# A change to a kernel

A Trainium2 kernel in raw Bass. Each change is traced through the code before it is run; then its result is given, and at the end why.

## The inputs

From the reference program:

~~~python
D_MODEL = 1024
BATCH = 1
SEQ = 128
DEPTH = 2
DEC_BATCH = 1
DEC_SEQ = 128
PAST_LEN = 128
GRID_W = 64
N_MIXERS = 2
N_MLA = (DEPTH + 1) // 2
N_HGRN = DEPTH // 2
N_DENSE = (DEPTH + 1) // 2
N_MOE = DEPTH // 2
N_MOD = 6
EPS = 1e-6
MLA_HEADS = 16
QK_NOPE = 64
QK_ROPE = 32
V_HEAD = 64
Q_LORA = 512
KV_LORA = 256
ROPE_AXIS = QK_ROPE // 2
ROPE_THETA = 10000.0
Q_BLOCK = 128
HG_EXPAND = 128
HG_HEADS = D_MODEL // HG_EXPAND
HG_DK = HG_EXPAND
HG_DV = D_MODEL // HG_HEADS
CHUNK = 16
D_FF = 2816
N_EXPERTS = 8
TOP_K = 2
E_FF = 3584
kernel_name = 'hybrid_mla_hgrn2_diffusion_step'
F32 = jnp.float32
_drawn_inputs = setup_inputs
def setup_inputs(seed: int = 0) -> dict:
    key = jax.random.key(seed)
    ks = iter(jax.random.split(key, 48))
    D = D_MODEL
    def nrm(shape, scale=1.0):
        return jax.random.normal(next(ks), shape, F32) * scale
    def gain(shape):
        return 1.0 + nrm(shape, 0.02)
    return {
        'x_prompt': nrm((BATCH, SEQ, D)),
        'x_sample': nrm((DEC_BATCH, DEC_SEQ, D)),
        'cache_ckv': nrm((DEC_BATCH, N_MLA, PAST_LEN, KV_LORA)),
        'cache_krope': nrm((DEC_BATCH, N_MLA, PAST_LEN, QK_ROPE)),
        'state_hgrn': nrm((DEC_BATCH, N_HGRN, 2, HG_HEADS, HG_DK, HG_DV), 0.5),
        'c': nrm((DEC_BATCH, D)),
        'c_ctx': nrm((D,)),
        'w_ada': nrm((DEPTH, D, N_MOD * D), 0.5 * D ** -0.5),
        'b_ada': nrm((DEPTH, N_MOD * D), 0.02),
        'norm_mix': gain((DEPTH, D)),
        'norm_ffn': gain((DEPTH, D)),
        'mla_w_dq': nrm((N_MLA, D, Q_LORA), D ** -0.5),
        'mla_q_norm': gain((N_MLA, Q_LORA)),
        'mla_w_uq': nrm((N_MLA, Q_LORA, MLA_HEADS, QK_NOPE + QK_ROPE), Q_LORA ** -0.5),
        'mla_w_dkv': nrm((N_MLA, D, KV_LORA + QK_ROPE), D ** -0.5),
        'mla_kv_norm': gain((N_MLA, KV_LORA)),
        'mla_w_uk': nrm((N_MLA, KV_LORA, MLA_HEADS, QK_NOPE), KV_LORA ** -0.5),
        'mla_w_uv': nrm((N_MLA, KV_LORA, MLA_HEADS, V_HEAD), KV_LORA ** -0.5),
        'mla_w_o': nrm((N_MLA, MLA_HEADS, V_HEAD, D), (MLA_HEADS * V_HEAD) ** -0.5),
        'hg_w_q': nrm((N_HGRN, D, D), D ** -0.5),
        'hg_w_f': nrm((N_HGRN, 2, D, D), D ** -0.5),
        'hg_w_i': nrm((N_HGRN, D, D), D ** -0.5),
        'hg_w_g': nrm((N_HGRN, D, D), D ** -0.5),
        'hg_lb_logits': nrm((N_HGRN, 2, D)),
        'hg_o_norm': gain((N_HGRN, HG_DV)),
        'hg_w_o': nrm((N_HGRN, D, D), D ** -0.5),
        'ffn_w1': nrm((N_DENSE, D, D_FF), D ** -0.5),
        'ffn_w3': nrm((N_DENSE, D, D_FF), D ** -0.5),
        'ffn_w2': nrm((N_DENSE, D_FF, D), D_FF ** -0.5),
        'moe_router': nrm((N_MOE, D, N_EXPERTS), D ** -0.5),
        'moe_w1': nrm((N_MOE, N_EXPERTS, D, E_FF), D ** -0.5),
        'moe_w3': nrm((N_MOE, N_EXPERTS, D, E_FF), D ** -0.5),
        'moe_w2': nrm((N_MOE, N_EXPERTS, E_FF, D), E_FF ** -0.5),
        'final_norm': gain((D,)),
    }
def setup_inputs(seed=0):
    import zlib
    import numpy as np
    out = dict(_drawn_inputs(seed))
    spreads = {}
    factors = {'cache_krope': 3.223,
     'state_hgrn': 3.553,
     'norm_mix': 2.792,
     'norm_ffn': 4.72,
     'mla_q_norm': 8.0,
     'mla_kv_norm': 3.062,
     'hg_o_norm': 20.589,
     'final_norm': 8.108}
    for name, (base, spread) in spreads.items():
        noise = np.random.default_rng([zlib.crc32(name.encode()), seed]).standard_normal(out[name].shape)
        drawn = base * np.exp(spread * noise) if base else spread * noise
        out[name] = __import__('jax').numpy.asarray(drawn.astype(out[name].dtype))
    for name, factor in factors.items():
        out[name] = (out[name] * factor).astype(out[name].dtype)
    return out
~~~

## The kernel

This version passes the check below. Parts that the changes do not touch are left out, as marked.

~~~python
from contextlib import ExitStack
import numpy as np
import concourse.bass as bass
from concourse import mybir
F32 = mybir.dt.float32
F32R = mybir.dt.float32r
I32 = mybir.dt.int32
U32 = mybir.dt.uint32
ALU = mybir.AluOpType
ACT = mybir.ActivationFunctionType
AX = mybir.AxisListType
P = 128
D = 1024
DC = D // P
G = 2
T = G * P
EPS = 1e-6
N_MOD = 6
SHIFT_MIX, SCALE_MIX, GATE_MIX, SHIFT_FFN, SCALE_FFN, GATE_FFN = range(N_MOD)
MC = N_MOD * DC
HEADS, NOPE, ROPE, VD = 16, 64, 32, 64
# ... lines 22 to 26 left out
ROPE_AXIS = ROPE // 2
THETA = 10000.0
HH, DK = 8, 128
CHUNK = 16
NCH = P // CHUNK
HQ = 4
# ... lines 33 to 36 left out
SLOT = 4096
RING = 7
EFB = 256
EB = E_FF // EFB
PIECE = 2048
NPC = 3 * EB
RAW = 6
PARTS = 6
FAR = 1.0e6
# ... lines 46 to 52 stand in the diff
N_CONST = _at
R_BADA, R_NMIX, R_NFFN = 0, 2 * MC, 2 * MC + 2 * DC
R_QN, R_KVN, R_ON, R_FIN, R_C, R_CCTX = 0, 4, 6, 7, 15, 23
ROWS_B = 31
def constants():
    c = np.zeros((P, N_CONST), np.float32)
    s = np.arange(P)[:, None]
    t = np.arange(P)[None, :]
    same = (s // CHUNK) == (t // CHUNK)
    mid_f = (t // CHUNK) * CHUNK + CHUNK // 2 - 1
    mid_b = (t // CHUNK) * CHUNK + CHUNK // 2
    def put(name, a):
        lo, hi = _CONST[name]
        c[:a.shape[0], lo:hi] = a
    put("ident", np.eye(P))
    put("within_f", (same & (s <= t)) * 1.0 - (same & (s <= mid_f)) * 1.0)
    put("within_b", (same & (s >= t)) * 1.0 - (same & (s >= mid_b)) * 1.0)
    j = np.arange(NCH)[None, :] * CHUNK
    put("mids_f", (s <= j + CHUNK // 2 - 1) * 1.0)
# ... lines 72 to 79 stand in the diff
    half = ROPE_AXIS // 2
    for a in range(2):
        for i in range(half):
            lo = NOPE + a * ROPE_AXIS + i
            rot[lo + half, lo] = -1.0
            rot[lo, lo + half] = 1.0
    put("rot", rot)
    tok = np.arange(P)
    inv = (np.float32(THETA) ** (-np.arange(0, ROPE_AXIS, 2, dtype=np.float32) / np.float32(ROPE_AXIS))).astype(np.float32)
    ar = (tok // GRID_W).astype(np.float32)[:, None] * inv
    ac = (tok % GRID_W).astype(np.float32)[:, None] * inv
    ang = np.concatenate([ar, ar, ac, ac], axis=1).astype(np.float32)
    for name, f in (("cos", np.cos), ("sin", np.sin)):
        lo, hi = _CONST[name]
        c[NOPE:QK, lo:hi] = f(ang).T
    return c
def hybrid_step(nc, a, out):
    with ExitStack() as ctx:
        def sb(name, shape, dt=F32):
            return ctx.enter_context(nc.sbuf_tensor(name, shape, dt))
        def sem(name):
            return ctx.enter_context(nc.semaphore(name))
        ARENA = 17800
        base = -(-nc.sbuf_base // 32) * 32
        pool_floats = sb("pool", [P, RING * SLOT + ARENA])
        ring = pool_floats[:, 0:RING * SLOT].rearrange("p (r n) -> p r n", r=RING)
        arena = pool_floats[:, RING * SLOT:RING * SLOT + ARENA]
# ... lines 107 to 117 left out
        def cut(lo, shape):
            n = int(np.prod(shape))
            assert lo + n <= ARENA, (lo, n)
            v = arena[:, lo:lo + n]
            if len(shape) == 2:
                v = v.rearrange("p (a b) -> p a b", a=shape[0])
            if len(shape) == 3:
                v = v.rearrange("p (a b c) -> p a b c", a=shape[0], b=shape[1])
            return v, lo + n
        x_rows, o = cut(0, (G, D))
# ... lines 128 to 132 left out
        v_tok, o = cut(o, (3, D))
# ... lines 134 to 139 left out
        assert o <= oT_end
# ... lines 141 to 147 left out
        silu_g, o = cut(0, (2, T))
        hid, o = cut(o, (3, T))
        ada_rows_ffn, o = cut(o, (512,))
        ada_rows_mla = hT[:, 0:2, :].rearrange("p a b -> p (a b)")
        l_tok, o = cut(0, (G, 2 * D))
# ... lines 153 to 167 stand in the diff
        def rounded_tensor(name, lo, shape):
            t = nc.alloc_sbuf_tensor_at(name, [P] + list(shape), F32R, offset=base + 4 * lo)
            return t, lo + int(np.prod(shape))
        parts_hi, lo = rounded_tensor("weights_high", RAW * PIECE, (PARTS, PIECE))
        parts_lo, lo = rounded_tensor("weights_low", lo, (PARTS, PIECE))
        heT_hi, lo = rounded_tensor("tokens_high", lo, (DC, P))
        heT_lo, lo = rounded_tensor("tokens_low", lo, (DC, P))
        hidT_hi, lo = rounded_tensor("hidden_high", lo, (2, EFB))
        hidT_lo, lo = rounded_tensor("hidden_low", lo, (2, EFB))
        h_tok, o = cut(lo - RING * SLOT, (G, D))
        y_e, o = cut(o, (D,))
# ... lines 179 to 197 left out
        over = sb("over", [1, 2], I32)
        y_rows = h_tok
        psum = ctx.enter_context(nc.psum_tensor("banks", [P, 8, 512], F32))
        bank = [psum[:, i, :] for i in range(8)]
        def con(name, rows=P):
            lo, hi = _CONST[name]
# ... lines 204 to 217 stand in the diff
        stores = sem("stores_done")
        rowsT = sem("rows_transposed")
        cols_ready = sem("cols_ready")
        cond_ready = sem("cond_ready")
        xt_ready = sem("x_transposed")
# ... lines 223 to 252 left out
        iq_ready, i_taken, q_taken = sem("iq_ready"), sem("i_taken"), sem("rq_taken")
        fr_ready = sem("front_ready")
        gm_done, diff_done = sem("mids_copied"), sem("diff_done")
        eq_done, ek_done, edge_exp, decay_done = (sem("eq_done"), sem("ek_done"), sem("edge_exp"),
                                                  sem("decay_done"))
# ... lines 258 to 266 stand in the diff
        chosen_ready, rank_ready = sem("chosen_ready"), sem("ranks_ready")
        plan_ready = sem("plan_ready")
        sel_ready = sem("selection_ready")
        ga_ready, ga_taken = sem("gather_ready"), sem("gather_taken")
        wt_ready, wt_taken = sem("weightsT_ready"), sem("weightsT_taken")
        piece_landed = [sem(f"piece_landed{i}") for i in range(RAW)]
# ... lines 273 to 286 left out
        def add(name, src):
            assert src.shape[1] * src.shape[2] <= SLOT
            blocks.append((name, src))
        NA = N_MOD * D // 512
# ... lines 291 to 305 left out
        ffn_blocks = [(lo, min(FB, D_FF - lo)) for lo in range(0, D_FF, FB)]
        for b, (lo, n) in enumerate(ffn_blocks):
            add(("w1", b), kmaj(a["ffn_w1"][0], slice(lo, lo + n)))
            add(("w3", b), kmaj(a["ffn_w3"][0], slice(lo, lo + n)))
            add(("w2", b), a["ffn_w2"][0][lo:lo + n, :].rearrange("(k p) n -> p k n", p=P))
            add_ada(1, 2 * b, 2 * b + 2)
        assert 2 * len(ffn_blocks) == NA
# ... lines 313 to 318 left out
        N0 = len(blocks)
        number = {b[0]: n for n, b in enumerate(blocks)}
        def spent(n):
            kind, *at = blocks[n][0]
            if kind == "ada":
                return ada_ready, NA * at[0] + at[1] + 1
            if kind == "f":
                return z_ready, 4 * at[0] + 2 * at[1] + 2
            if kind in ("w1", "w3", "w2"):
                f_end = sum(c for _, c in ffn_blocks[:at[0] + 1]) // P
                return (hid_used if kind == "w2" else gu_ready), f_end
            j = at[0] if at else 0
            return {"dq": (cq_ready, 2), "dkv": (cq_ready, 4), "uq": (uq_ready, 4 * j + 4),
                    "uk": (uk_ready, HEADS), "uv": (uv_ready, 6), "wo": (wo_ready, 2 * j + 2),
                    "i": (iq_ready, 2 * j + 2), "q": (iq_ready, 2 * j + 6), "g": (g_ready, 2 * j + 2),
                    "o": (wo_ready, 2 * j + 6)}[kind]
        AHEAD = 2
        assert NPC % RAW == 0 and NPC % PARTS == 0
        def landings(p):
            return sum(16 if i % 3 == 2 else 32 for i in range(p % RAW, p + 1, RAW))
        TURN_LANDINGS = [sum(16 if i % 3 == 2 else 32 for i in range(r, NPC, RAW)) for r in range(RAW)]
        def count_at(it, each, value):
            return it * each + value
        SHIFT = RING - 1 - (N0 - 1) % RING
        def slot(n, k, cols):
            return ring[:, (n + SHIFT) % RING, 0:k * cols].rearrange("p (k n) -> p k n", k=k)
        def have(pe, name):
            n = number[name]
            pe.wait_ge(landed[n % RING], 16 * (n // RING + 1))
            _, k, cols = blocks[n][1].shape
# ... lines 349 to 360 left out
        def _(sp):
            sp.wait_ge(consts_in, 16)
            sp.wait_ge(rows_in, 16 * 11)
            for n, (name, src) in enumerate(blocks):
                if n >= RING:
                    sp.wait_ge(*spent(n - RING))
                sp.dma_start(slot(n, src.shape[1], src.shape[2]), src).then_inc(landed[n % RING], 16)
            def load_piece(p, e):
                dst = raw[:, p % RAW, :]
                b, part = p % NPC // 3, p % 3
                if part < 2:
                    rows = slice(D // 2 * part, D // 2 * (part + 1))
                    dst = dst.rearrange("p (k w n) -> p k w n", k=DC // 2, w=2)
                    for w, name in enumerate(("moe_w1", "moe_w3")):
                        src = a[name][0, bass.ds(e, 1), rows, EFB * b:EFB * (b + 1)]
                        sp.dma_start(dst[:, :, w, :], src.rearrange("e (k p) n -> p (e k) n", p=P)).then_inc(piece_landed[p % RAW], 16)
                else:
                    src = a["moe_w2"][0, bass.ds(e, 1), EFB * b:EFB * (b + 1), :]
                    sp.dma_start(dst.rearrange("p (k n) -> p k n", k=EFB // P),
                                 src.rearrange("e (k p) n -> p (e k) n", p=P)).then_inc(piece_landed[p % RAW], 16)
            def expert_loads(it, e, e_next):
# ... lines 382 to 393 stand in the diff
                expert_loads(it, it, it + 1)
            expert_loads(NE - 1, NE - 1, 0)
            sp.wait_ge(plan_ready, 1)
            again = sp.value_load(over[0:1, 0:1], min_val=0, max_val=1)
            with sp.If(again > 0):
                with sp.Fori(NE, 2 * NE - 1) as it:
                    expert_loads(it, it - NE, it - (NE - 1))
                expert_loads(2 * NE - 1, NE - 1, 0)
            sp.end_ifs()
            for t in range(G):
# ... lines 404 to 427 stand in the diff
                return pe.matmul(o_, lhsT=l, rhs=r, start=start, stop=stop, skip_group_check=True)
            def chunk_product(dst, w, cols, rhs, kc):
                for k in range(kc):
                    last = mm(dst, w[:, k, cols], rhs[:, k, :], k == 0, k == kc - 1)
                return last
            def norm_sums(i, kc, src):
                pe.wait_ge(nsq, i + 1)
                for k in range(kc):
                    last = mm(bank[7][:, 0:T], ones[:, :], src[:, k, :], k == 0, k == kc - 1)
# ... lines 437 to 439 left out
            pe.transpose(bank[7][:, 0:P], rows_a, ident)
            pe.transpose(bank[7][:, P:P + ROWS_B], rows_b[0:ROWS_B, :], cst[0:ROWS_B, 0:ROWS_B]).then_inc(rowsT, 1)
            for j in range(4):
                for q in range(4):
                    k, g = (4 * j + q) // 2, q % 2
                    last = pe.transpose(bank[j][:, P * q:P * q + P], x_rows[:, g, P * k:P * k + P], ident)
                last.then_inc(xt_ready, 1)
            def ada_products(layer, j):
                w = have(pe, ("ada", layer, j))
                for k in range(DC):
                    q = k % 4
                    last = mm(ada_bank[layer][0][P // 4 * q:P // 4 * q + G, :], cond[:, k, :], w[:, k, :], k < 4, k >= DC - 4)
                last.then_inc(ada_ready, 1)
            def ada_turn(layer, j):
# ... lines 454 to 456 left out
                for m in range(4):
                    last = mm(ada_bank[layer][1][:, P * m:P * m + P], ada_rows(layer, j)[:, P * m:P * m + P], con("pick"), True, True)
# ... lines 459 to 486 left out
            pe.transpose(bank[4][0:QK, 2 * P:3 * P], krope_rows, ident).then_inc(cacheT, 1)
# ... lines 488 to 522 left out
            for j in range(5):
# ... lines 524 to 531 left out
                mm(dst, con("rot", QK), src, True, True).then_inc(rot_ready, 1)
# ... lines 533 to 536 left out
            for i in range(HEADS + 3):
                if i < HEADS:
# ... lines 539 to 546 left out
                    mm(bank[h % 2][:, P:KEYS], qT[0:QK, h, P:T], kT[0:QK, h, P:KEYS], True, True).then_inc(sc_ready, 1)
# ... lines 548 to 608 left out
            for j in range(8):
# ... lines 610 to 615 left out
                for k in range(DC):
                    last = mm(bank[j % 4][:, :], hT[:, k, P * g:P * g + P], w[:, k, :], k == 0, k == DC - 1)
                last.then_inc(z_ready, 1)
            for j in range(4):
# ... lines 620 to 622 left out
                for k in range(DC):
                    last = mm(bank[j][:, :], hT[:, k, P * g:P * g + P], w[:, k, :], k == 0, k == DC - 1)
# ... lines 625 to 632 left out
            def front(b):
                g, hq, n = b // 4, b // 2 % 2, b % 2
                way = "fb"[n]
                if b == 0:
                    pe.wait_ge(q_taken, 4)
                    pe.wait_ge(k_done, 8)
                else:
                    pe.wait_ge(kin_done, b)
                    pe.wait_ge(ek_done, b)
                    pe.wait_ge(gm_done, b)
                    if b <= 4:
                        pe.wait_ge(edge_exp, b)
                for h in range(HQ):
                    cols = slice(D * n + P * (HQ * hq + h), D * n + P * (HQ * hq + h) + P)
                    lo = _CONST["within_" + way][0]
                    mm(bank[h // 2][:, (P + NCH) * (h % 2):(P + NCH) * (h % 2 + 1)], l_tok[:, g, cols],
                       cst[:, lo:lo + P + NCH], True, True)
                    last = pe.transpose(bank[2][:, P * h:P * h + P], k_tok[:, g, cols], ident)
                if g == 0:
# ... lines 652 to 690 stand in the diff
                    c = (2 * j + m) % 4
                    last = chunk_product(bank[j][:, T * m:T * m + T], w, slice(P * c, P * c + P), hT, DC)
                last.then_inc(g_ready, 1)
            pe.wait_ge(nsq, 6)
            pe.wait_ge(g_taken, 4)
            for j in range(4):
                last = mm(bank[j][:, :], ones[:, :], o_sq[:, 2 * j:2 * j + 2, :].rearrange("p a b -> p (a b)"), True, True)
            last.then_inc(nsum, 1)
            pe.wait_ge(o_scaled, 1)
            out_projection(1, [("o", 0), ("o", 1)], rqT)
            norm_sums(6, DC, hT)
            pe.wait_ge(nout, 6)
            for j in range(4):
                g, q = j // 2, j % 2
                for m in range(4):
                    last = pe.transpose(bank[j][:, P * m:P * m + P], hT[:, 4 * q + m, P * g:P * g + P], ident)
                last.then_inc(htT, 1)
            pe.wait_ge(router_in, 16)
            for g in range(G):
                for k in range(DC):
                    last = mm(bank[7][:, NE * g:NE * g + NE], hT[:, k, P * g:P * g + P], router[:, k, :], k == 0, k == DC - 1)
            last.then_inc(lg_ready, 1)
            pe.wait_ge(chosen_ready, 1)
            mm(bank[7][:, 32:40], con("to_end_b"), chosen[:, 0, :], True, True)
            mm(bank[7][:, 40:48], con("to_end_b"), chosen[:, 1, :], True, False)
            mm(bank[7][:, 40:48], ones[:, :], chosen[:, 0, :], False, True)
            mm(bank[7][:, 48:56], ones[:, :], chosen[:, 0, :], True, False)
            mm(bank[7][:, 48:56], ones[:, :], chosen[:, 1, :], False, True).then_inc(rank_ready, 1)
            pe.wait_ge(plan_ready, 1)
            pe.wait_ge(ht_taken, 4)
            def gather(it1):
                pe.wait_ge(sel_ready, it1)
                for half in range(2):
                    for m in range(4):
                        c = 4 * half + m
                        for g in range(G):
                            last = mm(bank[5 + half][:, P * m:P * m + P], h_tok[:, g, P * c:P * c + P], sel[:, g, :], g == 0, g == 1)
                    last.then_inc(ga_ready, 1)
            def products(dst, x, w, start, stop):
                mm(dst, x[0], w[0], start, False)
                mm(dst, x[1], w[0], False, False)
                return mm(dst, x[0], w[1], False, stop)
            def expert(it):
# ... lines 734 to 748 left out
                def down(b):
# ... lines 750 to 752 left out
                    for m in range(2):
                        x = [t[:, b % 2, P * m:P * m + P] for t in (hidT_hi, hidT_lo)]
                        for half in range(2):
                            at = D * m + 512 * half
# ... lines 757 to 805 left out
        def _(act):
# ... lines 807 to 840 left out
            for h2 in range(HEADS // 2):
                act.wait_ge(uq_ready, h2 + 1)
                act.copy(qT[0:QK, 2 * h2:2 * h2 + 2, :], bank[h2 % 4][0:QK, :].rearrange("p (a b) -> p a b", a=2)).then_inc(uq_taken, 1)
                if h2 == 3:
                    root(3)
            for h in range(HEADS):
                act.wait_ge(uk_ready, h + 1)
                act.copy(kT[0:NOPE, h, :], bank[h % 4][0:NOPE, 0:KEYS]).then_inc(uk_taken, 1)
# ... lines 849 to 851 left out
            for i in range(HEADS + 3):
# ... lines 853 to 861 left out
                if 2 <= i < HEADS + 2:
# ... lines 863 to 868 left out
                    act.copy(probT[:, h % 2, :], bank[2 + h % 2][:, 0:KEYS]).then_inc(pt_taken, 1)
                if i >= 3 and (i - 3) % 2:
                    pair = (i - 3) // 2
                    act.wait_ge(ao_ready, 2 * pair + 2)
                    act.copy(oT[:, pair, :], bank[4 + pair % 2][:, 0:T]).then_inc(ao_taken, 1)
# ... lines 874 to 884 left out
            def z_place(tile, j):
                b, g = j // 2, j % 2
                lo = D * (b // 2) + 512 * (b % 2)
                return tile[:, g, lo:lo + 512]
            for j in range(9):
                if j < 8:
# ... lines 891 to 893 left out
                    then(act.activation(lz, lz, ACT.Exp, scale=-1.0))
                    act.activation(lz, lz, ACT.Ln, bias=1.0).then_inc(z_ln, 1)
                if j:
                    act.wait_ge(z_taken, j)
                    kz = z_place(k_tok, j - 1)
                    act.activation(kz, kz, ACT.Exp).then_inc(k_done, 1)
            for j in range(4):
                half, g = j // 2, j % 2
                act.wait_ge(iq_ready, j + 1)
                act.copy(i_tok[:, g, 512 * half:512 * half + 512], bank[j][:, :]).then_inc(i_taken, 1)
            def take_outputs(b):
                g, hq, n = b // 4, b // 2 % 2, b % 2
                act.wait_ge(ro_done, b + 1)
                if n:
# ... lines 908 to 940 stand in the diff
            for j in range(4):
                act.wait_ge(g_ready, j + 1)
                act.activation(sgT[:, 2 * j:2 * j + 2, :], bank[j][:, :].rearrange("p (a b) -> p a b", a=2), ACT.Silu).then_inc(g_taken, 1)
            act.wait_ge(nsum, 6)
            for j in range(4):
                last = act.activation(o_sq[:, 2 * j:2 * j + 2, :], bank[j][:, :].rearrange("p (a b) -> p a b", a=2), ACT.Ln,
                                      bias=eps[:, :], scale=1.0 / DK)
            then(last)
            act.activation(o_sq, o_sq, ACT.Exp, scale=-0.5).then_inc(o_rstd, 1)
            act.wait_ge(x_new, 3)
            act.dma_start(router, a["moe_router"][0].rearrange("(k p) e -> p k e", p=P)).then_inc(router_in, 16)
            def round_piece(it, p):
                act.wait_ge(piece_landed[p % RAW], count_at(it, TURN_LANDINGS[p % RAW], landings(p)))
# ... lines 954 to 959 left out
                act.copy(parts_hi[:, p % PARTS, :], raw[:, p % RAW, :]).then_inc(rounded, 1)
# ... lines 961 to 965 left out
            for j in range(4):
                g, q = j // 2, j % 2
                act.wait_ge(htT, j + 1)
                act.copy(h_tok[:, g, 512 * q:512 * q + 512], bank[j][:, :]).then_inc(ht_taken, 1)
            act.wait_ge(lg_max, 1)
            for g in range(G):
                last = act.activation(pr[:, g, :], lg[:, g, :], ACT.Exp, bias=small[:, g, 1:2], accum_out=small[:, g, 2:3])
            last.then_inc(lg_exp, 1)
            def take_gathered(it1):
                for half in range(2):
                    act.wait_ge(ga_ready, 2 * it1 - 1 + half)
                    act.copy(heT_hi[:, 4 * half:4 * half + 4, :],
                             bank[5 + half].rearrange("p (a b) -> p a b", a=4)).then_inc(he_hi, 1)
            def expert(it):
# ... lines 980 to 984 left out
                def hidden_high(b):
# ... lines 986 to 988 left out
                    act.copy(hidT_hi[:, b % 2, :], bank[4][:, 0:EFB]).then_inc(ehT_hi, 1)
                for b in range(EB):
                    if b:
                        silu(b - 1)
                    for part in range(3):
                        p = AHEAD + 3 * b + part
                        round_piece(it, p)
                        if part == 0:
                            if b:
                                hidden_high(b - 1)
                            else:
                                act.wait_ge(wt_ready, it + 1)
                                act.copy(wselT, bank[4][:, T:2 * T]).then_inc(wt_taken, 1)
# ... lines 1002 to 1005 left out
                for half in range(2):
                    act.copy(y_e[:, 512 * half:512 * half + 512], bank[2 + half]).then_inc(y_taken, 1)
# ... lines 1008 to 1019 left out
            for j in range(8):
                g, q = j // 4, j % 4
                act.wait_ge(yT_ready, j + 1)
                act.copy(y_rows[:, g, 256 * q:256 * q + 256], bank[j % 4][:, 0:256]).then_inc(yT_taken, 1)
        @block.vector
        def _(dve):
# ... lines 1026 to 1047 left out
            def residual(layer, gate, first_bank, ready=None):
                for c in range(DC):
                    if ready is not None and c % 2 == 0:
                        dve.wait_ge(ready[0], ready[1] + c // 2 + 1)
                    for g in range(G):
                        v = xT[:, c, P * g:P * g + P]
                        lo = T * (c % 2) + P * g
# ... lines 1055 to 1057 left out
            def ada_step(layer, s, first, end):
                if s > first:
# ... lines 1060 to 1062 left out
                    dve.tensor_tensor(mod[:, layer, c:c + 4, :],
                                      ada_bank[layer][1].rearrange("p (a b) -> p a b", a=4)[:, :, 0:G],
                                      bias.unsqueeze(2).broadcast_to([P, 4, G]), ALU.add).then_inc(ada_mod, 1)
# ... lines 1066 to 1068 left out
            def gains(layer, which, known):
                scale, row = ((SCALE_MIX, R_NMIX), (SCALE_FFN, R_NFFN))[which]
# ... lines 1071 to 1132 left out
            dve.tensor_copy(kT[NOPE:QK, 1:HEADS, :], kT[NOPE:QK, 0:1, :].broadcast_to([ROPE, HEADS - 1, KEYS])).then_inc(krep, 1)
            for i in range(HEADS + 1):
                if i < HEADS:
# ... lines 1136 to 1139 left out
                    dve.tensor_scalar(sneg[:, h, :], smax[:, h, :], -SCALE, None, ALU.mult).then_inc(neg_ready, 1)
                if i >= 1:
# ... lines 1142 to 1144 left out
                    dve.tensor_scalar(prob[:, h % 2, 0:P], prob[:, h % 2, 0:P], smax[:, h, 0:1], None, ALU.mult)
                    dve.tensor_scalar(prob[:, h % 2, P:KEYS], prob[:, h % 2, P:KEYS], smax[:, h, 1:2], None, ALU.mult).then_inc(prob_ready, 1)
# ... lines 1147 to 1154 left out
            for f in range(D_FF // P):
# ... lines 1156 to 1158 left out
                dve.tensor_tensor(hid[:, f % 3, :], silu_g[:, f % 2, :], bank[f % 2][:, T:2 * T], ALU.mult).then_inc(hid_ready, 1)
# ... lines 1160 to 1168 left out
            modulated_norm(4, 1, 0)
            for j in range(8):
                b, g = j // 2, j % 2
                lo = D * (b // 2) + 512 * (b % 2)
                lz, kz, z = l_tok[:, g, lo:lo + 512], k_tok[:, g, lo:lo + 512], bank[j % 4][:, :]
# ... lines 1174 to 1221 stand in the diff
            dve.scalar_tensor_tensor(rqT, rqT, cols_b[:, R_ON:R_ON + 1], sgT, ALU.mult, ALU.mult).then_inc(o_scaled, 1)
            residual(1, GATE_MIX, 0, (wo_ready, 4))
            dve.wait_ge(x_new, 3)
            modulated_norm(6, 1, 1)
            def split_piece(it, p):
                dve.wait_ge(rounded, count_at(it, NPC, p + 1))
                dve.tensor_tensor(parts_lo[:, p % PARTS, :], raw[:, p % RAW, :], parts_hi[:, p % PARTS, :].bitcast(F32),
                                  ALU.subtract).then_inc(split, 1)
            def tokens_low(it1):
                for half in range(2):
                    dve.wait_ge(he_hi, 2 * it1 - 1 + half)
                    v = slice(4 * half, 4 * half + 4)
                    dve.tensor_tensor(heT_lo[:, v, :], bank[5 + half].rearrange("p (a b) -> p a b", a=4),
                                      heT_hi[:, v, :].bitcast(F32), ALU.subtract).then_inc(he_lo, 1)
# ... lines 1236 to 1240 left out
            dve.tensor_scalar(small[:, :, 1:2], small[:, :, 0:1], -1.0, None, ALU.mult).then_inc(lg_max, 1)
            dve.wait_ge(lg_exp, 1)
            then(dve.reciprocal(small[:, :, 3:4], small[:, :, 2:3]))
            then(dve.tensor_tensor(pr, pr, small[:, :, 3:4].broadcast_to([P, G, NE]), ALU.mult))
# ... lines 1245 to 1250 left out
            then(dve.tensor_tensor(top[:, :, 0:2], top[:, :, 0:2], small[:, :, 5:6].broadcast_to([P, G, 2]), ALU.mult))
            iota = con("iota")
            for g in range(G):
# ... lines 1254 to 1257 left out
                then(dve.tensor_scalar(comb[:, g, :], oh[:, 0, :], top[:, g, 0:1], None, ALU.mult))
                then(dve.scalar_tensor_tensor(comb[:, g, :], oh[:, 1, :], top[:, g, 1:2], comb[:, g, :], ALU.mult, ALU.add))
# ... lines 1260 to 1263 left out
            for g in range(G):
                last = dve.scalar_tensor_tensor(rank_of[:, g, 0:NE], chosen[:, g, :], -FAR,
                                                bank[7][:, 32 + NE * g:32 + NE * g + NE], ALU.mult, ALU.add)
# ... lines 1267 to 1280 left out
            def expert(it):
                def hidden(b):
# ... lines 1283 to 1285 left out
                    dve.tensor_tensor(e_hid[:, b % 2, :], e_silu[:, b % 2, :], bank[b % 2][:, EFB:2 * EFB], ALU.mult).then_inc(ehid, 1)
                def hidden_low(b):
                    dve.wait_ge(ehT_hi, count_at(it, EB, b + 1))
                    dve.tensor_tensor(hidT_lo[:, b % 2, :], bank[4][:, 0:EFB], hidT_hi[:, b % 2, :].bitcast(F32),
                                      ALU.subtract).then_inc(ehT_lo, 1)
# ... lines 1291 to 1352 left out
~~~

## The check

Each version is built for the chip and then run in the instruction-level simulator with its race detector on. The run must end, and the outputs must be finite and agree with the reference within bounds. A version can fail by a data race, a semaphore race, a deadlock, NaN or inf, wrong values, a read of memory that it has not written, or a refusal by the build. The simulator fills memory that was never written with NaN and refuses most reads of bytes that still belong to an earlier tile.

## Change 1, to the kernel above

~~~diff
--- before.py
+++ after.py
@@ -46,7 +46,7 @@
 _CONST = {}
 _at = 0
 for _name, _n in (("ident", P), ("within_f", P), ("mids_f", NCH), ("within_b", P), ("mids_b", NCH),
-                  ("to_end_f", P), ("to_end_b", P), ("mask_f", P), ("mask_b", P), ("pick", P),
+                  ("to_end_f", P), ("to_end_b", P), ("mask_f", 2 * P), ("mask_b", 2 * P), ("pick", P),
                   ("iota", P), ("rot", QK), ("cos", P), ("sin", P)):
     _CONST[_name] = (_at, _at + _n)
     _at += _n
@@ -72,8 +72,10 @@
     put("mids_b", (s >= j + CHUNK // 2) * 1.0)
     put("to_end_f", (s > t) * 1.0)
     put("to_end_b", (s < t) * 1.0)
-    put("mask_f", (s <= t) * 1.0)
-    put("mask_b", (s >= t) * 1.0)
+    key = np.arange(2 * P)[None, :] % P
+    query = CHUNK * (NCH // 2 * (np.arange(2 * P)[None, :] // P) + s // 32) + s % 32
+    put("mask_f", (s % 32 < CHUNK) * (key <= query) * 1.0)
+    put("mask_b", (s % 32 < CHUNK) * (key >= query) * 1.0)
     put("pick", (s % (P // 4) == t) * (t < G) * 1.0)
     put("iota", np.broadcast_to(t, (P, P)))
     rot = np.zeros((QK, QK))
@@ -153,15 +155,24 @@
         k_tok, o = cut(o, (G, 2 * D))
         i_tok, o = cut(o, (G, D))
         rqT, o = cut(o, (HH, T))
-        q_in, o = cut(o, (HQ, P))
-        k_in, o = cut(o, (HQ, P))
-        edge, o = cut(o, (HQ, P))
+        state, o = cut(o, (2, HQ * P))
         attn, o = cut(o, (2, HQ * P))
-        state, o = cut(o, (HQ, P))
-        k_out, o = cut(o, (2, NCH * P))
-        gm, o = cut(o, (HQ, NCH))
-        gm_exp, o = cut(o, (HQ, NCH))
-        decay, o = cut(o, (HQ, NCH * NCH))
+        masked, o = cut(o, (2, HQ, 2 * P))
+        gm_exp, o = cut(o, (2, HQ * NCH))
+        loan = pool_floats[:, 0:3 * SLOT]
+        lo = 0
+        def borrow(shape):
+            nonlocal lo
+            v = loan[:, lo:lo + int(np.prod(shape))].rearrange("p (a b) -> p a b", a=shape[0])
+            lo += int(np.prod(shape))
+            assert lo <= 3 * SLOT
+            return v
+        q_in = borrow((2, HQ * P + CHUNK))
+        k_in = borrow((2, HQ * P))
+        edge = borrow((2, HQ * P))
+        gm = borrow((2, HQ * NCH))
+        decay = borrow((2, HQ * NCH * NCH))
+        k_out = borrow((HQ, NCH * P))
         sgT, _ = cut(0, (DC, T))
         o_sq, _ = cut(G * 2 * D, (DC, T))
         raw = nc.alloc_sbuf_tensor_at("pieces", [P, RAW, PIECE], F32, offset=base)
@@ -204,14 +215,16 @@
             return cst[0:rows, lo:hi]
         ident = con("ident")
         sums4 = psum[:, 0:2, 0:2 * (P + NCH)].rearrange("p a (b n) -> p a b n", b=2)
-        def pairs(v):
-            return v.rearrange("p (a b) n -> p a b n", a=2)
+        def pairs(v, n):
+            return v.rearrange("p (a b n) -> p a b n", a=2, n=n)
+        def heads(v):
+            return v.rearrange("p (a b) -> p a b", a=HQ)
         landed = [sem(f"weights_landed{i}") for i in range(RING)]
         rows_in = sem("rows_in")
         consts_in = sem("consts_in")
         cache_in = sem("cache_in")
         router_in = sem("router_in")
-        state_in = sem("state_in")
+        state_in = [sem(f"state_in{i}") for i in range(2)]
         sets = sem("memsets_done")
         dve_chain = sem("dve_chain")
         act_chain = sem("act_chain")
@@ -258,9 +271,9 @@
         qin_done, kin_done = sem("q_scaled"), sem("k_scaled")
         edge_done = sem("edge_done")
         ko_ready, ko_used = sem("scaled_keys_ready"), sem("scaled_keys_used")
-        at_done = sem("attn_masked")
+        at_done, at_turned, at_taken = sem("attn_masked"), sem("attn_transposed"), sem("attn_taken")
         ro_done, ro_taken = sem("rec_out_done"), sem("rec_out_taken")
-        st_taken, st_stored = sem("state_taken"), sem("state_stored")
+        st_taken, st_stored = sem("state_taken"), [sem(f"state_stored{i}") for i in range(2)]
         g_ready, g_taken = sem("g_ready"), sem("g_taken")
         htT, ht_taken = sem("h_transposed"), sem("h_taken")
         lg_ready, lg_max, lg_exp = sem("logits_ready"), sem("logits_max"), sem("logits_exp")
@@ -382,12 +395,9 @@
                 for p in range(AHEAD, NPC + AHEAD):
                     if p >= RAW or not isinstance(it, int) or it > 0:
                         sp.wait_ge(split, count_at(it, NPC, p - RAW + 1))
-                    else:
-                        sp.wait_ge(*spent(RAW_AFTER[p]))
                     load_piece(p, e if p < NPC else e_next)
-            RAW_AFTER = [max(n for n in range(N0) if (n + SHIFT) % RING == p // 2) for p in range(RAW)]
+            sp.wait_ge(ro_done, 8)
             for p in range(AHEAD):
-                sp.wait_ge(*spent(RAW_AFTER[p]))
                 load_piece(p, 0)
             expert_loads(0, 0, 1)
             with sp.Fori(1, NE - 1) as it:
@@ -404,24 +414,27 @@
                 sp.wait_ge(yT_taken, 4 * t + 4)
                 sp.dma_start(out[t][0], y_rows[:, t, :]).then_inc(stores, 16)
             sp.wait_ge(stores, 16 * 4)
-            sp.wait_ge(st_stored, 16 * 4)
+            for stored in st_stored:
+                sp.wait_ge(stored, 32)
         @block.gpsimd
         def _(pool):
             pool.memset(ones[:, :], 1.0).then_inc(sets, 1)
             pool.memset(eps[:, :], EPS).then_inc(sets, 1)
             for b in range(8):
                 g, hq, n = b // 4, b // 2 % 2, b % 2
+                place = heads(state[:, b % 2, :])
                 if g == 0:
                     pool.wait_ge(st_taken, b + 1)
                     pool.dma_start(out[4][0, 0, n, HQ * hq:HQ * hq + HQ].rearrange("h k v -> k h v"),
-                                   state).then_inc(st_stored, 16)
+                                   place).then_inc(st_stored[b % 2], 16)
                 else:
                     if b == 4:
-                        pool.wait_ge(st_stored, 64)
-                    else:
-                        pool.wait_ge(ro_done, b)
-                    pool.dma_start(state, a["state_hgrn"][0, 0, n, HQ * hq:HQ * hq + HQ]
-                                   .rearrange("h k v -> k h v")).then_inc(state_in, 16)
+                        for stored in st_stored:
+                            pool.wait_ge(stored, 32)
+                    if b >= 6:
+                        pool.wait_ge(ro_done, b - 1)
+                    pool.dma_start(place, a["state_hgrn"][0, 0, n, HQ * hq:HQ * hq + HQ]
+                                   .rearrange("h k v -> k h v")).then_inc(state_in[b % 2], 16)
         @block.tensor
         def _(pe):
             def mm(o_, l, r, start, stop):
@@ -652,39 +665,54 @@
                     cols = slice(D * n + P * HQ * hq, D * n + P * HQ * (hq + 1))
                     last = mm(bank[3][:, :], con("to_end_" + way), l_tok[:, g, cols], True, True)
                 last.then_inc(fr_ready, 1)
-            front(0)
-            for b in range(8):
-                g, hq, n = b // 4, b // 2 % 2, b % 2
-                ab = bank[4 + b % 2]
+            def scores(b):
                 pe.wait_ge(qin_done, b + 1)
-                if b >= 2:
-                    pe.wait_ge(at_done, b - 1)
                 for h in range(HQ):
                     pe.wait_ge(ko_ready, HQ * b + h + 1)
+                    if b and h % 2 == 0:
+                        pe.wait_ge(at_taken, 2 * (b - 1) + h // 2 + 1)
                     for c in range(NCH):
-                        last = mm(ab[:, P * h + CHUNK * c:P * h + CHUNK * c + CHUNK], k_out[:, h % 2, P * c:P * c + P],
-                                  q_in[:, h, CHUNK * c:CHUNK * c + CHUNK], True, True)
+                        r = 32 * (c % 4)
+                        at = 2 * P * (h % 2) + P * (c // 4)
+                        last = mm(bank[4 + h // 2][r:r + 32, at:at + P], q_in[:, b % 2, P * h + CHUNK * c:P * h + CHUNK * c + 32],
+                                  k_out[:, h, P * c:P * c + P], True, True)
                     last.then_inc(ko_used, 1)
-                if b < 7:
-                    front(b + 1)
+            def turn_scores(b):
+                for pair in range(2):
+                    pe.wait_ge(at_done, 2 * b + pair + 1)
+                    for m in range(4):
+                        h = 2 * pair + m // 2
+                        last = pe.transpose(bank[4 + pair][:, P * m:P * m + P], masked[:, b % 2, h, P * (m % 2):P * (m % 2) + P], ident)
+                    last.then_inc(at_turned, 1)
+            def outputs(b):
+                g, hq, n = b // 4, b // 2 % 2, b % 2
                 if n == 0 and b >= 2:
                     pe.wait_ge(ro_taken, b // 2)
-                pe.wait_ge(at_done, b + 1)
+                pe.wait_ge(at_taken, 2 * b + 2)
                 pe.wait_ge(edge_done, b + 1)
                 for h in range(HQ):
                     hh = HQ * hq + h
-                    last = mm(bank[6][:, P * h:P * h + P], i_tok[:, g, P * hh:P * hh + P], attn[:, n, P * h:P * h + P], n == 0 and h == 0, n == 1)
+                    last = mm(bank[6][:, P * h:P * h + P], i_tok[:, g, P * hh:P * hh + P], attn[:, b % 2, P * h:P * h + P], n == 0 and h == 0, n == 1)
                 if g == 1:
-                    pe.wait_ge(state_in, 16 * (b - 3))
+                    pe.wait_ge(state_in[b % 2], 16 * (b // 2 - 1))
                     for h in range(HQ):
-                        last = mm(bank[6][:, P * h:P * h + P], state[:, h, :], edge[:, h, :], False, True)
+                        last = mm(bank[6][:, P * h:P * h + P], state[:, b % 2, P * h:P * h + P], edge[:, b % 2, P * h:P * h + P], False, True)
                 else:
                     if b:
                         pe.wait_ge(st_taken, b)
                     for h in range(HQ):
                         hh = HQ * hq + h
-                        last = mm(bank[7][:, P * h:P * h + P], edge[:, h, :], i_tok[:, g, P * hh:P * hh + P], True, True)
+                        last = mm(bank[7][:, P * h:P * h + P], edge[:, b % 2, P * h:P * h + P], i_tok[:, g, P * hh:P * hh + P], True, True)
                 last.then_inc(ro_done, 1)
+            front(0)
+            for b in range(8):
+                if b < 7:
+                    front(b + 1)
+                scores(b)
+                if b:
+                    outputs(b - 1)
+                turn_scores(b)
+            outputs(7)
             for j in range(4):
                 w = have(pe, ("g", j // 2))
                 for m in range(2):
@@ -908,33 +936,46 @@
                     act.copy(rqT[:, HQ * hq:HQ * hq + HQ, P * g:P * g + P],
                              bank[6][:, :].rearrange("p (a b) -> p a b", a=HQ)).then_inc(ro_taken, 1)
                 if g == 0:
-                    if b:
-                        act.wait_ge(st_stored, 16 * b)
-                    act.copy(state, bank[7][:, :].rearrange("p (a b) -> p a b", a=HQ)).then_inc(st_taken, 1)
-            for b in range(8):
-                g, hq, n = b // 4, b // 2 % 2, b % 2
+                    if b >= 2:
+                        act.wait_ge(st_stored[b % 2], 16 * (b // 2))
+                    act.copy(state[:, b % 2, :], bank[7]).then_inc(st_taken, 1)
+            def exponentials(b):
+                g, now = b // 4, b % 2
                 act.wait_ge(fr_ready, b + 1)
-                if b:
-                    act.wait_ge(diff_done, b)
-                    act.wait_ge(edge_done, b)
-                act.copy(pairs(gm), sums4[:, :, :, P:P + NCH]).then_inc(gm_done, 1)
-                if b:
-                    act.wait_ge(ko_used, HQ * b)
-                act.activation(pairs(q_in), sums4[:, :, :, 0:P], ACT.Exp).then_inc(eq_done, 1)
-                if b:
-                    act.wait_ge(ko_ready, HQ * b)
-                act.activation(pairs(k_in), sums4[:, :, :, 0:P], ACT.Exp, scale=-1.0).then_inc(ek_done, 1)
+                if b >= 2:
+                    act.wait_ge(edge_done, b - 1)
+                    act.wait_ge(diff_done, b - 1)
+                act.copy(pairs(gm[:, now, :], NCH), sums4[:, :, :, P:P + NCH]).then_inc(gm_done, 1)
+                if b >= 2:
+                    act.wait_ge(ko_used, HQ * (b - 1))
+                act.activation(pairs(q_in[:, now, 0:HQ * P], P), sums4[:, :, :, 0:P], ACT.Exp).then_inc(eq_done, 1)
+                if b >= 2:
+                    act.wait_ge(ko_ready, HQ * (b - 1))
+                act.activation(pairs(k_in[:, now, :], P), sums4[:, :, :, 0:P], ACT.Exp, scale=-1.0).then_inc(ek_done, 1)
                 if g == 0:
-                    if b:
-                        act.wait_ge(ro_done, b)
-                    act.activation(edge, bank[3][:, :].rearrange("p (a b) -> p a b", a=HQ), ACT.Exp).then_inc(edge_exp, 1)
+                    if b >= 2:
+                        act.wait_ge(ro_done, b - 1)
+                    act.activation(edge[:, now, :], bank[3], ACT.Exp).then_inc(edge_exp, 1)
                 else:
                     act.wait_ge(gm_done, b + 1)
-                    act.activation(gm_exp, gm, ACT.Exp).then_inc(edge_exp, 1)
+                    act.activation(gm_exp[:, now, :], gm[:, now, :], ACT.Exp).then_inc(edge_exp, 1)
+            def decays(b):
                 act.wait_ge(diff_done, b + 1)
-                act.activation(decay, decay, ACT.Exp).then_inc(decay_done, 1)
+                act.activation(decay[:, b % 2, :], decay[:, b % 2, :], ACT.Exp).then_inc(decay_done, 1)
+            exponentials(0)
+            decays(0)
+            for b in range(8):
+                if b < 7:
+                    exponentials(b + 1)
+                    decays(b + 1)
                 if b:
                     take_outputs(b - 1)
+                for pair in range(2):
+                    act.wait_ge(at_turned, 2 * b + pair + 1)
+                    if b >= 2:
+                        act.wait_ge(ro_done, b - 1)
+                    act.copy(attn[:, b % 2, 2 * P * pair:2 * P * (pair + 1)].rearrange("p (a b) -> p a b", b=CHUNK),
+                             bank[4 + pair].rearrange("p (a b) -> p a b", b=32)[:, :, 0:CHUNK]).then_inc(at_taken, 1)
             take_outputs(7)
             act.wait_ge(ro_taken, 4)
             squares(5, o_sq, rqT)
@@ -1174,48 +1215,62 @@
                 dve.wait_ge(z_ln, j + 1)
                 then(dve.scalar_tensor_tensor(lz, z, 0.0, lz, ALU.min, ALU.subtract))
                 dve.tensor_tensor(kz, lz, z, ALU.subtract).then_inc(z_taken, 1)
-            dve.memset(attn, 0.0)
+            dve.memset(masked, 0.0)
             for j in range(4):
                 dve.wait_ge(iq_ready, j + 5)
                 dve.tensor_copy(rqT[:, 2 * j:2 * j + 2, :], bank[j][:, :].rearrange("p (a b) -> p a b", a=2)).then_inc(q_taken, 1)
             dve.wait_ge(q_taken, 4)
-            for b in range(8):
-                g, hq, n = b // 4, b // 2 % 2, b % 2
+            dve.memset(q_in[:, :, HQ * P:], 0.0)
+            def differences(b):
                 dve.wait_ge(gm_done, b + 1)
-                d4 = decay.rearrange("p a (c j) -> p a c j", c=NCH)
+                d4 = decay[:, b % 2, :].rearrange("p (a c j) -> p a c j", a=HQ, c=NCH)
+                g4 = heads(gm[:, b % 2, :])
                 for h in range(HQ):
-                    last = dve.tensor_tensor(d4[:, h], gm[:, h, :].unsqueeze(2).broadcast_to([P, NCH, NCH]),
-                                             gm[:, h, :].unsqueeze(1).broadcast_to([P, NCH, NCH]), ALU.subtract)
+                    last = dve.tensor_tensor(d4[:, h], g4[:, h, :].unsqueeze(2).broadcast_to([P, NCH, NCH]),
+                                             g4[:, h, :].unsqueeze(1).broadcast_to([P, NCH, NCH]), ALU.subtract)
                 then(last)
-                dve.tensor_scalar(decay, decay, 0.0, None, ALU.min).then_inc(diff_done, 1)
+                dve.tensor_scalar(decay[:, b % 2, :], decay[:, b % 2, :], 0.0, None, ALU.min).then_inc(diff_done, 1)
+            def scaled(b):
+                g, hq, n, now = b // 4, b // 2 % 2, b % 2, b % 2
+                qv, kv, ev = q_in[:, now, 0:HQ * P], k_in[:, now, :], edge[:, now, :]
                 dve.wait_ge(eq_done, b + 1)
-                dve.tensor_tensor(q_in, q_in, rqT[:, HQ * hq:HQ * hq + HQ, P * g:P * g + P], ALU.mult).then_inc(qin_done, 1)
+                dve.tensor_tensor(heads(qv), heads(qv), rqT[:, HQ * hq:HQ * hq + HQ, P * g:P * g + P], ALU.mult).then_inc(qin_done, 1)
                 dve.wait_ge(ek_done, b + 1)
-                dve.tensor_tensor(k_in, k_in, bank[2][:, :].rearrange("p (a b) -> p a b", a=HQ), ALU.mult).then_inc(kin_done, 1)
+                dve.tensor_tensor(kv, kv, bank[2], ALU.mult).then_inc(kin_done, 1)
                 dve.wait_ge(edge_exp, b + 1)
                 if g == 0:
-                    lo = D * n + P * HQ * hq
-                    dve.tensor_tensor(edge, edge, k_tok[:, g, lo:lo + P * HQ].rearrange("p (a b) -> p a b", a=HQ), ALU.mult).then_inc(edge_done, 1)
+                    at = D * n + P * HQ * hq
+                    dve.tensor_tensor(ev, ev, k_tok[:, g, at:at + P * HQ], ALU.mult).then_inc(edge_done, 1)
                 else:
-                    dve.wait_ge(ro_done, b)
+                    dve.wait_ge(ro_done, b - 1)
                     dve.wait_ge(qin_done, b + 1)
-                    dve.tensor_tensor(edge.rearrange("p a (c t) -> p (a c) t", c=NCH), q_in.rearrange("p a (c t) -> p (a c) t", c=NCH),
-                                      gm_exp.rearrange("p a c -> p (a c)").unsqueeze(2).broadcast_to([P, HQ * NCH, CHUNK]),
+                    dve.tensor_tensor(ev.rearrange("p (a t) -> p a t", t=CHUNK), qv.rearrange("p (a t) -> p a t", t=CHUNK),
+                                      gm_exp[:, now, :].unsqueeze(2).broadcast_to([P, HQ * NCH, CHUNK]),
                                       ALU.mult).then_inc(edge_done, 1)
+            differences(0)
+            scaled(0)
+            for b in range(8):
+                n = b % 2
                 dve.wait_ge(decay_done, b + 1)
                 dve.wait_ge(kin_done, b + 1)
+                d4 = decay[:, b % 2, :].rearrange("p (a c j) -> p a c j", a=HQ, c=NCH)
                 for h in range(HQ):
-                    if HQ * b + h >= 2:
-                        dve.wait_ge(ko_used, HQ * b + h - 1)
-                    dve.tensor_tensor(k_out[:, h % 2, :].rearrange("p (c j t) -> p c j t", c=NCH, j=NCH),
-                                      k_in[:, h, :].rearrange("p (j t) -> p j t", j=NCH).unsqueeze(1).broadcast_to([P, NCH, NCH, CHUNK]),
+                    if b:
+                        dve.wait_ge(ko_used, HQ * (b - 1) + h + 1)
+                    dve.tensor_tensor(k_out[:, h, :].rearrange("p (c j t) -> p c j t", c=NCH, j=NCH),
+                                      heads(k_in[:, b % 2, :])[:, h, :].rearrange("p (j t) -> p j t", j=NCH).unsqueeze(1).broadcast_to([P, NCH, NCH, CHUNK]),
                                       d4[:, h].unsqueeze(3).broadcast_to([P, NCH, NCH, CHUNK]), ALU.mult).then_inc(ko_ready, 1)
-                dve.wait_ge(ko_used, HQ * b + HQ)
-                if b >= 2:
-                    dve.wait_ge(ro_done, b - 1)
                 mask = con("mask_" + "fb"[n]).bitcast(U32)
-                dve.copy_predicated(attn[:, n, :].rearrange("p (a b) -> p a b", a=HQ), mask.unsqueeze(1).broadcast_to([P, HQ, P]),
-                                    bank[4 + b % 2][:, :].rearrange("p (a b) -> p a b", a=HQ)).then_inc(at_done, 1)
+                for pair in range(2):
+                    dve.wait_ge(ko_used, HQ * b + 2 * pair + 2)
+                    if b >= 2:
+                        dve.wait_ge(at_turned, 2 * (b - 2) + pair + 1)
+                    dve.copy_predicated(masked[:, n, 2 * pair:2 * pair + 2, :], mask.unsqueeze(1).broadcast_to([P, 2, 2 * P]),
+                                        bank[4 + pair].rearrange("p (a b) -> p a b", a=2)).then_inc(at_done, 1)
+                    if pair == 0 and b < 7:
+                        differences(b + 1)
+                if b < 7:
+                    scaled(b + 1)
             dve.wait_ge(o_rstd, 1)
             then(dve.tensor_tensor(rqT, rqT, o_sq, ALU.mult))
             dve.wait_ge(g_taken, 4)
~~~

### Trace

Step 1. Hunks in order.
- `_CONST`: `mask_f` and `mask_b` grow to 2P; `cst` grows by 256 floats.
- `constants()`: masks become rows of (chunk, query) against keys.
- Layout: `state`, `attn`, `masked`, `gm_exp` in the arena; `q_in`, `k_in`, `edge`, `gm`, `decay`, `k_out` in `loan` over ring floats 0..12287.
- Helpers `pairs`, `heads`; `state_in` and `st_stored` become pairs; new `at_turned`, `at_taken`.
- SP: `spent(RAW_AFTER[p])` waits give way to `ro_done` 8; final store waits are per parity.
- Pool: state stores and loads by parity.
- PE: `scores`, `turn_scores`, `outputs`, with `front(b+1)` first; banks 4 to 7.
- ACT: `exponentials`, `decays`, two-deep buffers, copies of banks 4 and 5 to `attn`.
- DVE: `differences`, `scaled`, four `k_out` places, masking into `masked`, memset of the `q_in` tail.

Step 2. Sizes. Arena: 1024 + 1024 + 2048 + 64 = 4160 floats, where the old list took 5440, so `cut` holds. Loan: q_in 2*528 = 1056, k_in 1024, edge 1024, gm 64, decay 512, k_out 4096; total 7776, under 12288 and within ring slots 0 and 1. `nonlocal lo` binds the `lo = 0` of `hybrid_step`. The constants add 1024 bytes per partition; the other allocations are left out, so the total cannot be formed.

Step 3. Do slots 0 and 1 still hold weights when the loan is written? `SHIFT` puts block N0-1 in slot 6, so slots 0 to 2 hold the seventh to fifth blocks from the end. The adding lines are left out; the order of use i, q, g, o gives i1, q0, q1. The first loan write is `dve.memset(q_in[:, :, HQ * P:], 0.0)` after `q_taken` 4, whose copies waited for `iq_ready` 8. ACT's first write waits `fr_ready` 1, and `front(0)` waits `q_taken` 4. Both follow the last read of those weights.

Step 4. `raw` covers the same floats 0..12287. Can a piece land too early? SP now waits `ro_done` 8 once, before every piece. `outputs(7)` waits `edge_done` 8 and `at_taken` 16; those follow `ko_used` 32, `decay_done` 8 and `edge_exp` 8, hence every loan read. The removed waits meant at most `iq_ready` 8 for these slots, which is earlier. Closed.

Step 5. Mask and scores indices. Chunk c of head h goes to rows 32*(c%4), columns 256*(h%2)+128*(c//4). For c = 5, h = 1: rows 32..63, columns 384..511. Mask row 32, column 128+key: query = 16*(4+1)+0 = 80 = 16*5. Correct. Starts 0, 32, 64, 96 are legal column tiles, M = 32, N = 128. Every matmul starts and stops alone, so clearing bits in its bank and quadrant costs no other sum.

Step 6. Is the 32-column window defined? At h = 3, c = 7 it is 496..527; the tail 512..527 is zeroed for both parities before `qin_done` 1 on the same in-order DVE queue. Other windows spill into columns already written. Rows with s%32 >= 16 are masked off, and `masked` was zeroed.

Step 7. Transpose and gather. Column in bank 4+pair is 128m+32cc+t with h = 2pair+m//2. The copy takes group 4m+cc, first 16, to 256pair+16(4m+cc)+t = 128h+16c+t. That is the query column of head h, with keys on partitions, as `attn` is used. A read of 16 groups of 16 matches 256 destination columns.

Step 8. Banks 4 and 5. DVE reads bank 4 at `ko_used` 4b+2 while PE writes bank 5 for h = 2, 3. PE transposes into bank 4 only after `at_done` 2b+1, ACT reads after `at_turned`, and the next scores wait `at_taken` 2(b-1)+h//2+1. For b = 3, h = 2 that is 6, the sixth copy. Every change of engine on a bank has a wait, as the Trainium skill's PSUM page demands per bank and quadrant.

Step 9. Two-deep buffers, b = 4. `exponentials(4)` waits `edge_done` 3, `diff_done` 3, `ko_used` 12, `ko_ready` 12: all readers of b = 2. `scaled(4)` overwrites edge[0] after `ro_done` 3, which is `outputs(2)`. `k_out[h]` waits `ko_used` 12+h+1, the read of b = 3. `masked[0]` waits `at_turned` 5 and 6 and `attn[0]` waits `ro_done` 3. `gm_exp` reuse is covered by `edge_done` b-1. DVE's new write of `decay` comes behind its wait for `ko_used` 14, which follows `ko_ready` 12 and so its own older read, itself after ACT's `decay_done` 3.

Step 10. Can front run over banks 0 to 3? `front(b)` keeps its waits on `kin_done`, `ek_done`, `gm_done`, and `edge_exp` for b <= 4. After `outputs(7)` the g products write them: `ko_ready` 32 follows `kin_done` 8 and `decay_done` 8, hence the last ACT reads.

Step 11. Deadlock, first trips. `exponentials(1)` and `decays(1)` precede the copies of b = 0; `decays(1)` needs `differences(1)`, behind `ko_used` 2, behind `front(1)` and `scores(0)`, which need only b = 0 work. `exponentials(2)` waits `ro_done` 1, from `outputs(0)` after `scores(1)`; those need `k_out(1)`, ready from `decay_done` 2. DVE waits meanwhile for `gm_done` 3, which precedes the edge wait.

Step 12. Middle and last. `outputs(4)` waits `ro_taken` 2 from `take_outputs(3)`, placed on ACT after `exponentials(5)`, whose waits stop at `ko_used` 16 and `edge_done` 4. `scaled(5)` waits `ro_done` 4, from `outputs(3)`, which precedes `front(6)`. In trip 7, `outputs(6)` needs copies of trip 6, already queued before `take_outputs(6)`. No cycle appears.

Step 13. State. Store b waits `st_taken` b+1; ACT rewrites parity b%2 at b = 2, 3 after 16. Loads 4 and 5 follow both counts at 32; loads 6 and 7 wait `ro_done` 5 and 6. PE waits 16, 16, 32, 32. Each parity has one DMA in flight per semaphore, so no partial count can satisfy a wait, the hazard the Trainium skill's DMA page describes for shared semaphores.

Step 14. Operands. `copy_predicated` has shapes [P,2,256] throughout; `heads(qv)` against rqT is [P,4,128]; edge is [P,32,16] with gm_exp order (h, c). DVE takes one PSUM input in each. Arena `state` under later `h_tok` is dead after `ro_done` 8, before those writes.

Step 15. No fault was found. The riskiest new access is the loan over ring slots shared with `raw`, closed by `sp.wait_ge(ro_done, 8)` and `dve.wait_ge(q_taken, 4)`. What stays open is the unformed SBUF total with 1 KiB more constants. The forecast is that the version passes.

Verdict before the run: it passes the check (chance of passing: 82 in 100).

### Result

The version passed the check.

## Why change 1 passed

A near version failed with a semaphore race:

~~~text
SemaphoreRace: Activation (I-5883) waits for semaphore $184 state_stored >= 16, which can be met by Pool (I-1288) (incremented it to 16) and also by Pool (I-1290) (incremented it to 32): on hardware the wait may pass after either.
~~~

From that version to this one (the hunks that bear on the fault; 3 others are left out):

~~~diff
--- before.py
+++ after.py
@@ -274,5 +274,5 @@
         at_done, at_turned, at_taken = sem("attn_masked"), sem("attn_transposed"), sem("attn_taken")
         ro_done, ro_taken = sem("rec_out_done"), sem("rec_out_taken")
-        st_taken, st_stored = sem("state_taken"), sem("state_stored")
+        st_taken, st_stored = sem("state_taken"), [sem(f"state_stored{i}") for i in range(2)]
         g_ready, g_taken = sem("g_ready"), sem("g_taken")
         htT, ht_taken = sem("h_transposed"), sem("h_taken")
@@ -426,12 +427,13 @@
                     pool.wait_ge(st_taken, b + 1)
                     pool.dma_start(out[4][0, 0, n, HQ * hq:HQ * hq + HQ].rearrange("h k v -> k h v"),
-                                   place).then_inc(st_stored, 16)
+                                   place).then_inc(st_stored[b % 2], 16)
                 else:
                     if b == 4:
-                        pool.wait_ge(st_stored, 64)
+                        for stored in st_stored:
+                            pool.wait_ge(stored, 32)
                     if b >= 6:
                         pool.wait_ge(ro_done, b - 1)
                     pool.dma_start(place, a["state_hgrn"][0, 0, n, HQ * hq:HQ * hq + HQ]
-                                   .rearrange("h k v -> k h v")).then_inc(state_in, 16)
+                                   .rearrange("h k v -> k h v")).then_inc(state_in[b % 2], 16)
         @block.tensor
         def _(pe):
@@ -936,5 +938,5 @@
                 if g == 0:
                     if b >= 2:
-                        act.wait_ge(st_stored, 16 * (b - 1))
+                        act.wait_ge(st_stored[b % 2], 16 * (b // 2))
                     act.copy(state[:, b % 2, :], bank[7]).then_inc(st_taken, 1)
             def exponentials(b):
~~~

With two `state` halves, two state stores can be in flight together. ACT copies b = 0 and b = 1 without a store wait (`if b >= 2:`), and Pool issues each store once `st_taken` reaches b + 1.

In the near version both stores raised one semaphore, and ACT's b = 2 copy waited `16 * (b - 1)` = 16. The message names that shape: a wait for `state_stored >= 16` that Pool I-1288 or I-1290 can meet. The two are likely the stores of b = 0 and b = 1. The rule comes from the message, and the Trainium skill's DMA page gives the chip's reason: two DMAs on one semaphore can fill a count before the earlier one has landed.

Here `.then_inc(st_stored[b % 2], 16)` and `act.wait_ge(st_stored[b % 2], 16 * (b // 2))` give each half its own count. Store 2 waits `st_taken` 3, which ACT raises only after store 0's 16 has arrived. Store 3 follows store 1 through `st_taken` 4 in the same way. The passing kernel before the change had one `state` place, and its `act.wait_ge(st_stored, 16 * b)` let only one store be in flight.

The trace in hindsight. The forecast was right. Step 13 decided it: stores by parity, ACT's rewrite at b = 2 and 3 after 16, and one DMA in flight per semaphore. Step 15 ranked the loan as riskier, but the near version failed at step 13's place.

Step 12 is false in "whose waits stop at `ko_used` 16 and `edge_done` 4": `exponentials(5)` also waits `fr_ready` 6, and `decays(5)` waits `diff_done` 6. Both come from trip 4, before `outputs(4)`, so the close stands.

Step 14 is false in "DVE takes one PSUM input in each": of the three it lists, only `copy_predicated` reads a bank; the `qv` and `ev` products read none.

Step 3 rested on left-out lines for the block order. The result settles step 2's open SBUF total for the build.

To carry over. When a single buffer becomes two and its stores may overlap, check whether a wait for the first store's count can be met by the second, and whether each half has its own semaphore with one DMA in flight.
